# A change to a kernel

A Trainium2 kernel in raw Bass. Each change is traced through the code before it is run; then its result is given, and at the end why.

## The inputs

From the reference program:

~~~python
D_MODEL = 1024
BATCH = 1
SEQ = 256
DEPTH = 2
MEM_LEN = 256
MIX_WIDTH = D_MODEL
NSA_WIDTH = MIX_WIDTH // 2
POOL_WIDTH = MIX_WIDTH - NSA_WIDTH
HEAD_DIM = 64
N_HEADS = NSA_WIDTH // HEAD_DIM
N_KV_HEADS = 2
GROUP = N_HEADS // N_KV_HEADS
KV_WIDTH = N_KV_HEADS * HEAD_DIM
ROPE_DIM = HEAD_DIM // 4
ROPE_THETA = 500000.0
CMP_LEN = 32
CMP_STRIDE = 16
CMP_HIDDEN = 256
SEL_BLOCK = 64
SEL_TOP_N = 16
N_LOCAL_BLOCKS = 2
WINDOW = 512
Q_BLOCK = 128
N_BRANCH = 3
POOL_WINDOWS = (2, 4, 8, 16)
N_POOL_GROUPS = len(POOL_WINDOWS)
POOL_GROUP = POOL_WIDTH // N_POOL_GROUPS
IN_WIDTH = NSA_WIDTH + 6 * KV_WIDTH + N_HEADS * N_BRANCH + POOL_WIDTH
X_HEADS = 4
X_HEAD_DIM = D_MODEL // X_HEADS
D_FF = 2816
N_EXPERTS = 8
TOP_K = 2
D_FF_EXPERT = 3584
N_DENSE = (DEPTH + 1) // 2
N_MOE = DEPTH // 2
EPS = 1e-6
kernel_name = "hybrid_nsa_pool_moe_block"
~~~

The reference program's inputs, by name, type and shape:

~~~text
x: float32 [1, 256, 1024]
mem: float32 [1, 256, 1024]
norm_mix: float32 [2, 1024]
w_in: float32 [2, 1024, 1816]
cmp_pe_k: float32 [2, 32, 64]
cmp_w1_k: float32 [2, 2048, 256]
cmp_b1_k: float32 [2, 256]
cmp_w2_k: float32 [2, 256, 64]
cmp_pe_v: float32 [2, 32, 64]
cmp_w1_v: float32 [2, 2048, 256]
cmp_b1_v: float32 [2, 256]
cmp_w2_v: float32 [2, 256, 64]
w_pool: float32 [2, 4, 128, 128]
pool_scale: float32 [2, 512]
w_out: float32 [2, 1024, 1024]
norm_x: float32 [2, 1024]
norm_mem: float32 [2, 1024]
wq_x: float32 [2, 1024, 1024]
wk_x: float32 [2, 1024, 1024]
wv_x: float32 [2, 1024, 1024]
wo_x: float32 [2, 1024, 1024]
norm_ffn: float32 [2, 1024]
ffn_wg: float32 [1, 1024, 2816]
ffn_wu: float32 [1, 1024, 2816]
ffn_wd: float32 [1, 2816, 1024]
moe_router: float32 [1, 1024, 8]
moe_wg: float32 [1, 8, 1024, 3584]
moe_wu: float32 [1, 8, 1024, 3584]
moe_wd: float32 [1, 8, 3584, 1024]
norm_final: float32 [1024]
~~~

## The kernel

This version passes the check below. Parts that the changes do not touch are left out, as marked.

~~~python
from contextlib import ExitStack
import numpy as np
import concourse.bass as bass
from concourse import mybir
F32 = mybir.dt.float32
F32R = mybir.dt.float32r
BF16 = mybir.dt.bfloat16
I32 = mybir.dt.int32
ALU = mybir.AluOpType
ACT = mybir.ActivationFunctionType
AX = mybir.AxisListType.X
P = 128
DEPTH, SEQ, D = 2, 256, 1024
NT = SEQ // P
KD = D // P
HEADS, HD, GRP = 8, 64, 4
NSA_W, POOL_W, IN_W = 512, 512, 1816
# ... lines 18 to 22 left out
E, MOE_STEP, MOE_STEPS = 8, 512, 7
CAP = 96
PIECE = 32
RING = 7
HALF = 3 * P
SMALL_CAP, QUART = 64, 256
SMALL_AT = (1, 3)
LAST_STATIC, N_SMALL = 5, 4
RANK_OF_ITEM = (0, 4, 1, 5, 2, 3)
DOWN_SLOT = (0, 1, 2, 0, 1, 2, 1)
NCOL = 17
# ... lines 34 to 43 left out
SMALL_W = _o
CONST = {}
_o = 0
for _n, _w in (("band", 4 * 384), ("ident", 128), ("below", 128), ("iota", 128), ("jlt", 64), ("cos", 32), ("sin", 32),
               ("cmp_mask", 128), ("causal", 256)):
# ... lines 49 to 55 stand in the diff
PER_LAYER = (LAYER_SPLITS + FF_FILLS[0], LAYER_SPLITS + FF_FILLS[1])
MOE_FILLS = (LAYER_SPLITS + PER_LAYER[0], LAYER_SPLITS + PER_LAYER[1], FF_FILLS[2])
MOE_USED = FF_FILLS
def build(nc, x_d, mem_d, wl_d, wf_d, wm_d, small_d, const_d, router_d, gfin_d, out_d):
    ctx = ExitStack()
    with ctx:
        base = 16512
        def at(name, off, shape, dt=F32):
            return nc.alloc_sbuf_tensor_at(name, [P] + shape, dt, offset=base + off)
        def sem(name):
            return ctx.enter_context(nc.semaphore(name))
        K = 1024
# ... lines 68 to 92 left out
        C = 192 * K
        small = at("small", C, [SMALL_W])
        const = at("const", C + 3360, [CONST_KEEP])
        o = C + 3360 + 4 * CONST_KEEP
        router = at("router", o, [KD, E]); o += 256
        ident_bf = at("ident_bf", o, [P], BF16); o += 256
        causal_bf = at("causal_bf", o, [256], BF16); o += 512
# ... lines 100 to 136 stand in the diff
        keys = at("keys", 28 * K, [NT, NCOL])
        combs = at("combs", 28 * K + 256, [NT, NCOL])
        items_i = at("items_i", 28 * K + 512, [NCOL + 2], I32)
        items_f = at("items_f", 28 * K + 640, [NCOL + 2])
        gfin = at("gfin", 24 * K, [D])
        xT = at("xT", 32 * K, [KD, SEQ])
        router_g = at("router_g", 40 * K, [KD, E])
        id_tmp = at("id_tmp", 41 * K, [P])
# ... lines 145 to 148 left out
        PS = ctx.enter_context(nc.psum_tensor("PS", [P, 8, 512], F32))
        def bank(i):
            return PS[:, i, :]
        def cst(n, a=0, b=None):
            off, w = CONST[n]
            return const[:, off + a:off + (w if b is None else b)]
# ... lines 155 to 157 left out
        ident = cst("ident")
        f32 = lambda ap: ap.bitcast(F32)
        def part(row, q):
            return row.rearrange("p (h q n) -> p q h n", h=2, q=2)[:, q]
# ... lines 162 to 173 left out
        w_used = [sem(f"w_used{i}") for i in range(3)]
# ... lines 175 to 197 left out
        x_half, f_ssq, f_ms, f_rstd = sem("x_half"), sem("f_ssq"), sem("f_ms"), sem("f_rstd")
# ... lines 199 to 202 left out
        xs_half, fT_done, fn_hi, fn_lo = sem("xs_half"), sem("fT_done"), sem("fn_hi"), sem("fn_lo")
        router_ready, lg_done, rv, r_exp, pos_done, items_ready = (sem("router_ready"), sem("lg_done"), sem("rv"), sem("r_exp"),
                                                                   sem("pos_done"), sem("items_ready"))
        xT_act, xT_dve, member_ready, gt_ready = sem("xT_act"), sem("xT_dve"), sem("member_ready"), sem("gt_ready")
# ... lines 207 to 209 left out
        oh_ready, gath_done, e_ready = sem("oh_ready"), sem("gath_done"), sem("e_ready")
        mt_done, ma_done = sem("mt_done"), sem("ma_done")
        md_moved = sem("md_moved")
# ... lines 213 to 220 stand in the diff
        def unit_probs(u):
            return (probs[0][:], probs[1][:], probs[0][:, 0:1024], probs[0][:, 1024:2048])[u]
        block = ctx.enter_context(nc.Block())
        @block.sync
        def _(sp):
            xr = x_d.rearrange("(t p) d -> p t d", p=P)
            i0, i1 = CONST["ident"][0], CONST["ident"][0] + P
# ... lines 228 to 242 left out
            for l in range(DEPTH):
# ... lines 244 to 256 left out
                if l < 1:
# ... lines 258 to 285 left out
                    sp.wait_ge(w_used[2], FF_FILLS[2])
# ... lines 287 to 291 left out
            def load_up(e, p):
                sp.dma_start(ring[p % RING][:].rearrange("p k n -> p (k n)"),
                             wm_d[bass.ds(e, 1), p // 2, p % 2, :, :].rearrange("o p n -> p (o n)")).then_inc(ring_in[p % RING], 16)
            def load_item(it, e, e_before, first=False, last=False):
                for p in range(RING if first else 0, 2 * MOE_STEPS):
                    kind = (p - RING) % 2
                    if last and p in (10, 12):
                        sp.wait_ge(w_used[2], it * MOE_STEPS + (MOE_USED[2] + (p - 10) // 2 + 1))
                        load_down(e, 3 + (p - 10) // 2)
# ... lines 301 to 308 stand in the diff
                        load_down(e_before, 5)
                    if p == 4:
                        sp.wait_ge(w_used[2], it * MOE_STEPS + (MOE_USED[2] - 2))
                        load_down(e_before, 6)
                        load_down(e, 0)
                    if p == 8 and not first:
                        sp.wait_ge(w_used[2], it * MOE_STEPS + MOE_USED[2])
                        load_down(e, 1)
                        load_down(e, 2)
                    if p in (10, 12) and not last:
                        sp.wait_ge(w_used[2], it * MOE_STEPS + (MOE_USED[2] + (p - 10) // 2 + 1))
# ... lines 320 to 337 left out
            n_items = sp.value_load(items_i[0:1, NCOL:NCOL + 1], min_val=E, max_val=2 * E)
            n_large = sp.value_load(items_i[0:1, NCOL + 1:NCOL + 2], min_val=E - N_SMALL, max_val=2 * E - N_SMALL)
            n_last = n_large + (N_SMALL - 1)
# ... lines 341 to 344 left out
            last = sp.value_load(items_i[0:1, bass.ds(n_last, 1)], min_val=0, max_val=E - 1)
# ... lines 346 to 351 left out
            for i, (t, hf) in enumerate(((0, 0), (0, 1), (1, 1))):
                sp.wait_ge(first_ready, i + 1)
                sp.dma_start(part(out_d[t * P:(t + 1) * P, :], hf), part(xs[:, t, :], hf)).then_inc(out_done, 16)
            sp.wait_ge(out_done, 16 * 2 * NT)
        @block.gpsimd
        def _(pool):
            pool.dma_start(small[:, 0:32], small_d[0, :, 0:32]).then_inc(gain_in, 16)
            pool.memset(stat[:, 2:4], -0.5).then_inc(consts_ready, 1)
            pool.memset(v_bd[:], 0.0).then_inc(consts_ready, 1)
            pool.wait_ge(consts_ready, 2)
            pool.wait_ge(second_in, 16)
            pool.dma_start(small[:, 32:SMALL_W], small_d[0, :, 32:SMALL_W]).then_inc(small_in, 16)
# ... lines 364 to 366 left out
            for l in range(DEPTH):
# ... lines 368 to 376 left out
                    pool.wait_ge(f_ms, l * 4 + 2 * t + 2)
                    nc.gpsimd.tensor_tensor(stat[:, 6 + t:7 + t], stat[:, 4 + t:5 + t], stat[:, 2:3], ALU.pow).then_inc(f_rstd, 1)
                if l < DEPTH - 1:
# ... lines 380 to 418 stand in the diff
                nc.gpsimd.tensor_tensor(part(xs[:, t, :], 0), part(x[:, t, :], 0), part(gfin[:], 0), ALU.mult).then_inc(xs_half, 1)
            pool.wait_ge(f_ms, DEPTH * 4 + 2)
            nc.gpsimd.tensor_tensor(stat[:, 6:8], stat[:, 4:6], stat[:, 2:4], ALU.pow).then_inc(f_rstd, 1)
        @block.scalar
        def _(act):
            def hi(slot, loads, n=4096, raw=None):
                act.wait_ge(w_in_ring[slot], loads * 16)
                nc.scalar.activation(whi[slot][:, 0:n], (raw or stage[slot])[:, 0:n], ACT.Copy).then_inc(w_hi[slot], 1)
            def squares(src, ready=None):
                for t in range(NT):
                    if ready is not None:
                        act.wait_ge(x_ready, ready + (t + 1))
# ... lines 431 to 676 left out
            def normed(t):
                act.wait_ge(f_rstd, NT + t + 1)
                nc.scalar.activation(x_normed[:, t, :], x[:, t, :], ACT.Copy, scale=stat[:, 6 + t:7 + t]).then_inc(fn_hi, 1)
# ... lines 680 to 684 left out
            nc.scalar.activation(xT[:, :, 0:P], PS[:, 0:2, :].rearrange("p b (k t) -> p (b k) t", k=4), ACT.Copy).then_inc(xT_act, 1)
            normed(0)
            half_square(1, 1, 1)
# ... lines 688 to 696 stand in the diff
                    return
                nc.scalar.activation(down_rows[0:CAP, :, 0:HALF], PS[0:CAP, 2:4, 0:HALF], ACT.Copy, scale=gate_slot[0:CAP, :])
                nc.scalar.activation(rows_raw[CAP:P], PS[CAP:P, 2:4, 0:HALF], ACT.Copy).then_inc(md_hi, 1)
                act.wait_ge(md_hi, n_read)
                for t in range(3):
                    act.dma_start(down_rows[t * PIECE:(t + 1) * PIECE, :, HALF:512], rows_raw[CAP:P, :, t * P:(t + 1) * P]).then_inc(md_moved, 16)
            def rest_of(n_moved):
                act.wait_ge(md_moved, n_moved)
                nc.scalar.activation(down_rows[0:CAP, :, HALF:512], down_rows[0:CAP, :, HALF:512], ACT.Copy, scale=gate_slot[0:CAP, :]).then_inc(md_hi, 1)
            def last_half(steps, hf):
                act.wait_ge(w_used[0], steps + (MOE_USED[0] + hf + 1))
                nc.scalar.activation(down_last[:, hf, :], bank(2 + hf)[:, 0:QUART], ACT.Copy).then_inc(md_hi, 2 - hf)
            def last_square(hf, t):
                act.wait_ge(x_half, DEPTH * 4 + 2 * hf + t + 1)
                nc.scalar.activation(part(junk[:, t, :], hf), part(x[:, t, :], hf), ACT.Square,
                                     accum_out=stat[:, 64 + 2 * hf + t:65 + 2 * hf + t]).then_inc(f_ssq, 1)
            def turned(n, small):
# ... lines 714 to 720 stand in the diff
                    begin = first and s == 0
                    if s == 0:
                        for b in range(2):
                            act.wait_ge(gath_done, it * 2 + (b + 1))
                            for k in range(4 * b, 4 * b + 4):
                                ins = nc.scalar.activation(e_in[:, k, 0:slots], bank(6 + b)[:, (k % 4) * P:(k % 4) * P + slots], ACT.Copy,
                                                           scale=sml("g_ffn", k, k + 1))
                            ins.then_inc(e_ready, 1)
                    if begin:
                        act.wait_ge(rv, RV_DIF)
# ... lines 731 to 739 stand in the diff
                    nc.scalar.activation(hid_tok[:, 0, 0:cols], bank(0)[:, 0:cols], ACT.Silu).then_inc(f_silu, 1)
                    if s == 1 and not first and not small_before:
                        rest_of(n_moved)
            item(0, False, False, first=True)
# ... lines 744 to 763 stand in the diff
                for t in range(NT):
                    last_square(hf, t)
            act.wait_ge(xs_half, 2 * NT + 2)
            act.wait_ge(f_rstd, DEPTH * NT + 1)
            nc.scalar.activation(part(xs[:, 1, :], 0), part(xs[:, 1, :], 0), ACT.Copy, scale=stat[:, 7:8]).then_inc(fin_ready, 1)
            act.wait_ge(fin_ready, 1)
            act.dma_start(part(out_d[P:2 * P, :], 0), part(xs[:, 1, :], 0)).then_inc(out_done, 16)
        @block.tensor
        def _(pe):
            mm = nc.tensor.matmul
# ... lines 774 to 800 left out
            def scores(l, u, br, tt):
# ... lines 802 to 804 left out
                for b in range(nb):
                    hb = 512 // nk
                    rows = mask.unsqueeze(1).to_broadcast([P, hb, nk])
                    mm(bank(b0 + b).rearrange("p (h n) -> p h n", h=hb), ident_bf[:], rows, start=True, stop=False,
                       skip_group_check=True)
                for i in range(HEADS):
                    h = (i % 2) * GRP + i // 2
                    rows, c = head(h)
                    b, o_ = divmod((i // 4 * 4 + i % 2 * 2 + i % 4 // 2 if u < 2 else h) * nk, 512)
# ... lines 814 to 868 left out
            def mix_part(l, c, t, ks, done=True):
                wh, wl = weights(c % 2, ZW)
                tok = slice(t * P, (t + 1) * P)
# ... lines 872 to 907 left out
            for l in range(DEPTH):
# ... lines 909 to 1115 left out
                if l < 1:
# ... lines 1117 to 1130 left out
                    def up(kind, t, first=False):
# ... lines 1132 to 1139 left out
                        for n in range(2):
                            for k in range(KD):
                                if first and kind == 0 and n == 0 and k % 4 == 0:
                                    pe.wait_ge(fn_lo, 2 + k // 4 + 1)
                                cols = slice(n * P, (n + 1) * P)
                                ins = pair_product(bank(2 * kind + n).rearrange("p (a n) -> p a n", a=2), wh[:, k, cols], wl[:, k, cols], pairB, k)
                        ins.then_inc(w_used[slot], 1)
                    def down(t, first=False, last=False):
# ... lines 1148 to 1154 left out
                        for tt in range(NT):
                            tok = slice(tt * P, (tt + 1) * P)
                            for hf in range(2):
                                cols = slice(hf * 512, (hf + 1) * 512)
# ... lines 1159 to 1196 left out
            pe.wait_ge(x_half, 7)
# ... lines 1198 to 1201 left out
            pe.wait_ge(x_half, 8)
# ... lines 1203 to 1211 left out
            mm(bank(4)[:, 24:32], ones_bf[:], member_bf[:, 0:E], start=False, stop=True, skip_group_check=True).then_inc(pos_done, 1)
            mm(bank(5)[:, 32:40], ones_bf[:], member_bf[:, 0:E], start=True, stop=False)
            mm(bank(5)[:, 32:40], ones_bf[:], member_bf[:, E:2 * E], start=False, stop=True).then_inc(pos_done, 1)
            keep_busy(6, 11)
            def gather(it, slots):
                pe.wait_ge(oh_ready, it + 1)
                for k in range(KD):
                    out, cols = bank(6 + k // 4)[:, (k % 4) * P:(k % 4) * P + slots], slice(k * P, (k + 1) * P)
                    for t in range(NT):
# ... lines 1221 to 1230 stand in the diff
                    ins = nc.tensor.transpose(bank(4)[:, c * P:(c + 1) * P], hid_tok[:, 1, c * P:(c + 1) * P], ident)
                ins.then_inc(mt_done, 1)
            def down_half(s, hf, start, stop):
                w, cols = down_ring[DOWN_SLOT[s]], hf * 512
                for c in range(4):
                    for t in range(3):
                        a = a_T[:, c * P + t * PIECE:c * P + (t + 1) * PIECE] if c < 3 else a_T[:, t * P + CAP:(t + 1) * P]
# ... lines 1238 to 1244 left out
            def down_small(s, q, start, stop, w=None):
                w = down_ring[DOWN_SLOT[s]] if w is None else w
                for i, (c, hh) in enumerate(((0, 0), (0, 1), (1, 0), (1, 1))):
                    for h in range(2):
                        for t in range(2):
                            rows, a0 = h * SMALL_CAP + t * PIECE, c * P + hh * SMALL_CAP + t * PIECE
# ... lines 1251 to 1266 left out
            def up_e(it, s, kind, first, small):
# ... lines 1268 to 1273 left out
                if not (first and s == 0):
                    pe.wait_ge(f_mul if kind else f_silu, n + FF_STEPS)
                w = ring[r]
                for k in range(KD):
                    if kind == 0 and s == 0 and k % 4 == 0:
                        pe.wait_ge(e_ready, it * 2 + (k // 4 + 1))
                    if small:
                        for h in range(2):
                            for t in range(2):
                                rows, toks = h * SMALL_CAP + t * PIECE, slice(t * PIECE, (t + 1) * PIECE)
# ... lines 1284 to 1286 left out
                    for t in range(3):
                        rows = slice(t * PIECE, (t + 1) * PIECE)
                        mm(bank(kind)[rows, 0:3 * P], e_in[:, k, rows], w[:, k, 0:3 * P], start=(k == 0), stop=(k == KD - 1),
                           skip_group_check=True)
                    for t in range(3):
                        ins = mm(bank(kind)[CAP:P, t * P:(t + 1) * P], e_in[:, k, t * PIECE:(t + 1) * PIECE], w[:, k, 3 * P:4 * P],
                                 start=(k == 0 and t == 0), stop=(k == KD - 1), skip_group_check=True)
                ins.then_inc(w_used[kind], 1)
            def item(it, small, small_before, n_read=None, first=False, last=False, slots_next=CAP):
                for s in range(MOE_STEPS):
                    n = it * MOE_STEPS + s
# ... lines 1298 to 1325 stand in the diff
                        pe.wait_ge(ma_done, steps)
                    down_small(6, hf, False, True, down_end[1]).then_inc(w_used[0], 1)
                def last_rows(hf):
                    pe.wait_ge(md_hi, n_items * 2 + hf)
                    for tt in range(NT):
                        for h in range(2):
                            rows = slice(h * SMALL_CAP, (h + 1) * SMALL_CAP)
                            ins = mm(bank(last_bank(hf, tt) + h)[:, 0:QUART], onehot_T[rows, tt * P:(tt + 1) * P], down_last[rows, hf, :],
                                     start=True, stop=True, skip_group_check=True)
# ... lines 1335 to 1341 stand in the diff
            gather(0, CAP)
            item(0, False, False, first=True, slots_next=SMALL_CAP)
            for it in range(1, LAST_STATIC):
                item(it, it in SMALL_AT, it - 1 in SMALL_AT, it * 2 - 1, slots_next=SMALL_CAP if it + 1 in SMALL_AT else CAP)
            pe.wait_ge(items_ready, 1)
            n_items = pe.value_load(items_i[0:1, NCOL:NCOL + 1], min_val=E, max_val=2 * E)
            with pe.If(n_items == E):
# ... lines 1349 to 1355 stand in the diff
                n_end = n_large + (N_SMALL - 2)
                with pe.Fori(LAST_STATIC, n_end) as it:
# ... lines 1358 to 1364 stand in the diff
            def lo(slot, fill, n=4096, raw=None):
                dve.wait_ge(w_hi[slot], fill)
                V.tensor_tensor(wlo[slot][:, 0:n], (raw or stage[slot])[:, 0:n], f32(whi[slot][:, 0:n]), ALU.subtract).then_inc(w_lo[slot], 1)
            def lo_layer(l, s):
                lo(s % 2, l * PER_LAYER[s % 2] + (s // 2 + 1), KD * ZW if s < 4 else 4096, third if s == 2 else None)
            def both_parts(b):
                return PS[:, b:b + 2, :].rearrange("p b (a n) -> p b n a", a=2)
            def norm_scale(src, n):
                dve.wait_ge(ssq_done, n)
                V.tensor_scalar(stat[:, 4:6], stat[:, 0:2], 1.0 / D, EPS, ALU.mult, ALU.add).then_inc(ms_done, 1)
# ... lines 1375 to 1444 left out
            def mix_lo(t, h, nth):
                dve.wait_ge(m_hi, nth)
                for k in range(4 * h, 4 * h + 4):
                    tok = slice(t * P, (t + 1) * P)
# ... lines 1449 to 1472 left out
            for l in range(DEPTH):
# ... lines 1474 to 1657 left out
                if l < 1:
# ... lines 1659 to 1665 left out
                    def norm_tile(t):
                        for h in range(2):
                            dve.wait_ge(fn_hi, 2 * t + h + 1)
                            for k in range(4 * h, 4 * h + 4):
                                tok = slice(t * P, (t + 1) * P)
# ... lines 1671 to 1724 left out
                    def mix_ms(t):
                        dve.wait_ge(m_ssq, NT + 2 * t + 1)
                        V.tensor_scalar(stat[:, 68 + t:69 + t], stat[:, 64 + 2 * t:65 + 2 * t], 1.0 / D, EPS, ALU.mult, ALU.add).then_inc(m_ms, 1)
# ... lines 1728 to 1745 left out
            def step(ins):
                ins.then_inc(rv, 1)
                n_rv[0] += 1
                dve.wait_ge(rv, n_rv[0])
            cross_add(1, 0, 0)
            dve.wait_ge(router_in, 16)
# ... lines 1752 to 1762 stand in the diff
            cross_add(1, 1, 0)
            first_ms(1, 1)
# ... lines 1765 to 1791 left out
            dve.wait_ge(pos_done, 1)
# ... lines 1793 to 1795 left out
            def first_onehots():
                for t in range(NT):
                    ins = V.tensor_scalar(onehot[:, t, 0:CAP], cst("iota", 0, CAP), 1.0, keys[:, t, 0:1], ALU.add, ALU.is_equal)
                return ins
            def onehots(it, nth):
                V.scalar_tensor_tensor(out=slot_row[:], in0=slot_step[:], scalar=is_small[:, bass.ds(it, 1)], in1=slot_large[:], op0=ALU.mult, op1=ALU.add) \
# ... lines 1802 to 1820 stand in the diff
            step(V.tensor_tensor(rt[:, 208:224], rt[:, 176:192], rt[:, 0:16], ALU.mult))
            V.tensor_reduce(v1, w0, AX, ALU.add)
            step(V.tensor_reduce(v2, w1_, AX, ALU.add))
# ... lines 1824 to 1835 stand in the diff
                step(V.reciprocal(g1, gsum))
                step(V.tensor_tensor(g2, g1, ex, ALU.mult))
# ... lines 1838 to 1844 stand in the diff
            along = lambda v: v.unsqueeze(1).to_broadcast([P, E, E])
            across = lambda v: v.unsqueeze(2).to_broadcast([P, E, E])
            rank, short, ov, ov3 = rt[:, 768:776], rt[:, 776:784], rt[:, 288:296], rt[:, 640:648]
            n_over, wanted = rt[:, 320:321], rt[:, 784:784 + len(RANK_OF_ITEM)]
            def order_of_experts():
                dve.wait_ge(pos_done, 2)
# ... lines 1851 to 1866 left out
            def items_of_experts():
# ... lines 1868 to 1912 left out
                step(V.tensor_tensor(tmp7, mine, iota8.unsqueeze(1).to_broadcast([P, n_st, E]), ALU.mult))
                V.tensor_reduce(items_f[:, n_st:n_st + E], tmp, AX, ALU.add)
                V.tensor_reduce(items_f[:, 0:n_st], tmp7, AX, ALU.add)
                V.memset(is_small[:], 0.0)
                V.tensor_scalar(items_f[:, NCOL:NCOL + 1], n_all, float(E), None, ALU.add)
                step(V.tensor_scalar(items_f[:, NCOL + 1:NCOL + 2], n_all, float(E - N_SMALL), None, ALU.add))
                V.tensor_copy(items_i[:], items_f[:])
# ... lines 1920 to 1942 stand in the diff
                    if first and s == 0:
                        rest_of_routing()
# ... lines 1945 to 1990 stand in the diff
            V.tensor_scalar(stat[:, 68:70], stat[:, 64:66], 1.0 / D, EPS, ALU.mult, ALU.add).then_inc(f_ms, 1)
            dve.wait_ge(gfin_in, 16)
            def last_gain(t):
                dve.wait_ge(x_half, DEPTH * 4 + 2 + t + 1)
                V.tensor_tensor(part(xs[:, t, :], 1), part(x[:, t, :], 1), part(gfin[:], 1), ALU.mult).then_inc(x_half, 1)
# ... lines 1996 to 2003 left out
            V.tensor_scalar(part(xs[:, 0, :], 0), part(xs[:, 0, :], 0), stat[:, 6:7], None, ALU.mult).then_inc(first_ready, 1)
            dve.wait_ge(x_half, DEPTH * 4 + 6)
            V.tensor_scalar(part(xs[:, 0, :], 1), part(xs[:, 0, :], 1), stat[:, 6:7], None, ALU.mult).then_inc(first_ready, 1)
            V.tensor_scalar(part(xs[:, 1, :], 1), part(xs[:, 1, :], 1), stat[:, 7:8], None, ALU.mult).then_inc(first_ready, 1)
def layouts(inputs):
# ... lines 2009 to 2013 left out
    cols = np.concatenate([q, kv(2), kv(4), kv(0), kv(1), kv(3), kv(5), np.arange(o2, o3), np.arange(o3, IN_W)])
# ... lines 2015 to 2035 left out
    small = np.zeros((DEPTH, P, SMALL_W), f)
    def put(n, v):
        o, w = SMALL[n]
        small[:, :, o:o + w] = v.reshape(DEPTH, P, w)
# ... lines 2040 to 2051 left out
def constants():
    f = np.float32
    c = np.zeros((P, CONST_W), f)
    def put(n, v):
        o, w = CONST[n]
        c[:, o:o + w] = np.broadcast_to(v, (P, w))
# ... lines 2058 to 2069 left out
    tok = np.arange(SEQ).reshape(NT, P)
# ... lines 2071 to 2094 left out
~~~

## The check

Each version is built for the chip and then run in the instruction-level simulator with its race detector on. The run must end, and the outputs must be finite and agree with the reference within bounds. A version can fail by a data race, a semaphore race, a deadlock, NaN or inf, wrong values, a read of memory that it has not written, or a refusal by the build. The simulator fills memory that was never written with NaN and refuses most reads of bytes that still belong to an earlier tile.

## Change 1, to the kernel above

~~~diff
--- before.py
+++ after.py
@@ -49,7 +49,7 @@
     CONST[_n] = (_o, _w)
     _o += _w
 CONST_W = _o
-RV_DIF = 18
+RV_DIF = 15
 CONST_KEEP = CONST["causal"][0]
 LAYER_SPLITS = 7
 FF_FILLS = (FF_STEPS - 1, FF_STEPS, FF_STEPS + 1)
@@ -100,37 +100,28 @@
         stat = at("stat", o, [80]); o += 320
         gates = at("gates", o, [NT, 24]); o += 192
         k_cmp_T = at("k_cmp_T", o, [16]); o += 64
-        v_bd = at("v_bd", o, [2, 256]); o += 2048
+        v_bd = at("v_bd", o, [2, 256]); v_bd_at = o; o += 2048
         fold = at("fold", o, [2, 32]); o += 256
         hid = at("hid", T + 48384, [2, 2, 2 * N_CMP])
         hid_pre = z[:, 0, 0:256]
-        MOE = 32 * K
-        hid_tok = at("hid_tok", MOE, [2, 3 * P])
-        a_T = at("a_T", MOE + 4096, [3 * P])
-        down_rows, rows_raw = at("down_rows", MOE + 8192, [2, 512]), at("rows_raw", MOE + 12288, [2, HALF])
+        hid_tok = at("hid_tok", 20 * K, [2, 3 * P])
+        a_T = at("a_T", v_bd_at, [3 * P])
+        down_rows, rows_raw = at("down_rows", 8 * K, [2, 512]), at("rows_raw", 12 * K, [2, HALF])
         down_ring = [at(f"down{i}", T + i * 16 * K, [4, D]) for i in range(3)]
         down_end = [at(f"down_end{i}", o_, [4, D]) for i, o_ in enumerate((48 * K, 96 * K))]
-        down_last = at("down_last", MOE + 8192, [2, QUART])
+        down_last = at("down_last", 20 * K, [2, QUART])
         onehot, onehot_T = at("onehot", 29 * K + 512, [NT, P], F32R), at("onehot_T", 30 * K + 512, [SEQ])
         x_normed = at("x_normed", C + 1312, [NT, D])
-        slot_large, slot_step, slot_row = (at(n, 20 * K + 512 * i, [P]) for i, n in enumerate(("slot_large", "slot_step", "slot_row")))
-        is_small, tok_times, row_base, row_used = (at(n, 22 * K + 96 * i, [NCOL])
-                                                   for i, n in enumerate(("is_small", "tok_times", "row_base", "row_used")))
-        upper = at("upper", 22 * K + 512, [1])
-        sums = nc.dram_tensor("sums", (SEQ + P, D), F32, kind="Internal").ap()
-        info_tok = at("info_tok", 28 * K + 768, [NT, 4])
-        info_next = at("info_next", 28 * K + 800, [4])
-        row_f = at("row_f", 28 * K + 832, [1])
-        put_next, put_now = (at(n, 28 * K + 896 + 32 * i, [1], I32) for i, n in enumerate(("put_next", "put_now")))
-        pool_step = at("pool_step", 28 * K + 992, [1])
-        tok_id, spare, spare_neg = stat[:, 72:74], stat[:, 74:75], stat[:, 75:76]
+        slot_large, slot_step, slot_row = (at(n, o_, [P]) for n, o_ in (("slot_large", C + 160), ("slot_step", C + 672), ("slot_row", 23 * K)))
+        is_small = at("is_small", 23 * K + 512, [NCOL])
+        gate_tok = at("gate_tok", 28 * K + 768, [NT])
         gate_slot = stat[:, 62:63]
         rstd_mix = stat[:, 70:72]
         f_sil, f_act = at("f_sil", 16 * K, [512]), at("f_act", 18 * K, [512])
         f_hi, f_lo = at("f_hi", 20 * K, [2, SEQ], F32R), at("f_lo", 22 * K, [2, SEQ], F32R)
         f_hi_last, f_lo_last = at("f_hi_last", 24 * K, [2, SEQ], F32R), at("f_lo_last", 26 * K, [2, SEQ], F32R)
         e_in = at("e_in", 16 * K, [KD, P])
-        ring = [at(f"ring{i}", o_, [KD, MOE_STEP]) for i, o_ in enumerate((48 * K, 96 * K, 64 * K, 80 * K, 112 * K, 128 * K, 0))]
+        ring = [at(f"ring{i}", o_, [KD, MOE_STEP]) for i, o_ in enumerate((48 * K, 96 * K, 64 * K, 80 * K, 112 * K, 128 * K, 32 * K))]
         p_cmp = at("p_cmp", T + 18688, [16, 32])
         l_cmp = at("l_cmp", T + 47360, [16, 16])
         rt = at("rt", 24 * K, [1024])
@@ -213,8 +204,8 @@
         md_hi, ohT_done, ohT_ready, sc_done = sem("md_hi"), sem("ohT_done"), sem("ohT_ready"), sem("sc_done")
         slot_done = sem("slot_done")
         exp_table, s_half, nm_half, exps_half = sem("exp_table"), sem("s_half"), sem("nm_half"), sem("exps_half")
-        fin_ready, put_done, sums_in = sem("fin_ready"), sem("put_done"), sem("sums_in")
-        info_done, put_ready, row_done = sem("info_done"), sem("put_ready"), sem("row_done")
+        fin_ready, scat_done, scat_added = sem("fin_ready"), sem("scat_done"), sem("scat_added")
+        gate_ready = sem("gate_ready")
         first_ready = sem("first_ready")
         att_steps = [(0, 0), (0, 1), (1, 0), (1, 1), None, (2, 0), (3, 0)]
         units = [(0, 1), (1, 1), (0, 0), (1, 0)]
@@ -301,8 +292,7 @@
                     sp.wait_ge(w_used[kind], it * MOE_STEPS + ((p - RING) // 2 + 1 + MOE_USED[kind]))
                     load_up(e, p)
                     if first and p == 8:
-                        sp.wait_ge(fn_hi, 2 * NT + NT)
-                        sp.wait_ge(put_done, 32)
+                        sp.wait_ge(pos_done, 2)
                         load_up(e, 6)
                     if p == 0:
                         sp.wait_ge(w_used[2], it * MOE_STEPS + (MOE_USED[2] - 4))
@@ -380,39 +370,8 @@
                     pool.wait_ge(fn_hi, 4)
                     pool.wait_ge(fn_lo, 4)
                     pool.dma_start(small[:], small_d[l + 1]).then_inc(small_in, 16)
-            pool.wait_ge(x_half, 8)
-            for t in range(NT):
-                pool.dma_start(sums[t * P:(t + 1) * P, :], x[:, t, :]).then_inc(put_done, 16)
-            def put(it, small_before):
-                pool.drain()
-                pool.wait_ge(md_hi, it * 2)
-                pool.wait_ge(put_ready, it)
-                pool.wait_ge(put_done, it * 16 + 16)
-                nc.gpsimd.tensor_tensor(pool_step[:], stat[:, 2:3], stat[:, 3:4], ALU.mult)
-                if small_before:
-                    pool.indirect_dma_start(out=sums.rearrange("r (h n) -> (r h) n", h=2), out_offset=bass.IndirectOffsetOnAxis(ap=put_now[:], axis=0),
-                                            in_=down_rows[:, 0, :], in_offset=None, compute_op=ALU.add).then_inc(put_done, 16)
-                else:
-                    pool.indirect_dma_start(out=sums, out_offset=bass.IndirectOffsetOnAxis(ap=put_now[0:CAP, :], axis=0),
-                                            in_=down_rows[0:CAP].rearrange("p b n -> p (b n)"), in_offset=None,
-                                            compute_op=ALU.add).then_inc(put_done, 16)
             pool.wait_ge(items_ready, 1)
             pool.dma_start(gfin[:], gfin_d.partition_broadcast(P)).then_inc(gfin_in, 16)
-            n_items = pool.value_load(items_i[0:1, NCOL:NCOL + 1], min_val=E, max_val=2 * E)
-            for it in range(1, LAST_STATIC):
-                put(it, it - 1 in SMALL_AT)
-            n_large = pool.value_load(items_i[0:1, NCOL + 1:NCOL + 2], min_val=E - N_SMALL, max_val=2 * E - N_SMALL)
-            n_last = n_large + (N_SMALL - 1)
-            n_end = n_large + (N_SMALL - 2)
-            with pool.Fori(LAST_STATIC, n_end) as it:
-                put(it, False)
-            put(n_end, False)
-            put(n_last, True)
-            pool.drain()
-            pool.wait_ge(put_done, n_items * 16 + 16)
-            pool.wait_ge(w_used[1], n_items * MOE_STEPS + MOE_USED[1])
-            nc.gpsimd.tensor_tensor(pool_step[:], stat[:, 2:3], stat[:, 3:4], ALU.mult)
-            pool.dma_start(x[:], sums[0:SEQ, :].rearrange("(t p) d -> p t d", p=P)).then_inc(sums_in, 16)
             pool.wait_ge(gfin_in, 16)
             for t in range(NT):
                 pool.wait_ge(x_half, DEPTH * 4 + t + 1)
@@ -688,9 +647,10 @@
             act.wait_ge(fT_done, 7)
             nc.scalar.activation(xT[:, 0:4, P:2 * P], bank(2).rearrange("p (k t) -> p k t", k=4), ACT.Copy).then_inc(xT_act, 1)
             normed(1)
-            def rows_of(it, small_before, n_read):
-                act.wait_ge(put_ready, it)
-                act.wait_ge(put_done, it * 16 + 16)
+            def rows_of(it, small_before, n_read, n_scat):
+                act.wait_ge(gate_ready, it)
+                if n_scat is not None:
+                    act.wait_ge(scat_done, n_scat)
                 if small_before:
                     nc.scalar.activation(down_rows[:, 0, :].rearrange("p (q n) -> p q n", q=2), PS[:, 2:4, 0:QUART], ACT.Copy,
                                          scale=gate_slot).then_inc(md_hi, 2)
@@ -714,7 +674,7 @@
                 cols = QUART if small else HALF
                 act.wait_ge(mt_done, n)
                 nc.scalar.activation(a_T[:, 0:cols], bank(4)[:, 0:cols], ACT.Copy).then_inc(ma_done, 1)
-            def item(it, small, small_before, n_read=None, n_moved=None, first=False):
+            def item(it, small, small_before, n_read=None, n_moved=None, first=False, n_scat=None, last=False):
                 cols, slots = (QUART, SMALL_CAP) if small else (HALF, CAP)
                 for s in range(MOE_STEPS):
                     n = it * MOE_STEPS + s
@@ -731,9 +691,14 @@
                         nc.scalar.activation(rt[:, 260:262], rt[:, 258:260], ACT.Exp).then_inc(r_exp, 1)
                     else:
                         turned(n, small if s else small_before)
+                        if s == 5:
+                            if not last:
+                                act.wait_ge(gate_ready, it + 1)
+                            act.wait_ge(ohT_done, it + 1)
+                            nc.scalar.activation(onehot_T[:], bank(5)[:, P:P + SEQ], ACT.Copy).then_inc(ohT_ready, 1)
                         if s == 1 and not first:
                             act.wait_ge(w_used[2], it * MOE_STEPS + MOE_USED[2])
-                            rows_of(it, small_before, n_read)
+                            rows_of(it, small_before, n_read, n_scat)
                     act.wait_ge(w_used[0], n + (MOE_USED[0] + 1))
                     if not begin:
                         act.wait_ge(f_mul, n + FF_STEPS)
@@ -744,20 +709,17 @@
             act.wait_ge(items_ready, 1)
             n_items = act.value_load(items_i[0:1, NCOL:NCOL + 1], min_val=E, max_val=2 * E)
             for it in range(1, LAST_STATIC):
-                item(it, it in SMALL_AT, it - 1 in SMALL_AT, it * 2 - 1, 48 * sum(i not in SMALL_AT for i in range(it)))
+                item(it, it in SMALL_AT, it - 1 in SMALL_AT, it * 2 - 1, 48 * sum(i not in SMALL_AT for i in range(it)),
+                     n_scat=2 * (it - 1) if it > 1 else None)
             n_large = act.value_load(items_i[0:1, NCOL + 1:NCOL + 2], min_val=E - N_SMALL, max_val=2 * E - N_SMALL)
             n_last = n_large + (N_SMALL - 1)
             n_end = n_large + (N_SMALL - 2)
             with act.Fori(LAST_STATIC, n_end) as it:
-                item(it, False, False, it * 2 - 1, (it - len(SMALL_AT)) * 48)
-            item(n_end, True, False, n_large * 2 + 3, n_large * 48)
-            item(n_last, True, True, n_large * 2 + 5)
+                item(it, False, False, it * 2 - 1, (it - len(SMALL_AT)) * 48, n_scat=it * 2 - 2)
+            item(n_end, True, False, n_large * 2 + 3, n_large * 48, n_scat=n_large * 2 + 2)
+            item(n_last, True, True, n_large * 2 + 5, n_scat=n_large * 2 + 4, last=True)
             steps = n_items * MOE_STEPS
             turned(steps, True)
-            act.wait_ge(ohT_done, 1)
-            nc.scalar.activation(onehot_T[:], bank(5)[:, 0:SEQ], ACT.Copy).then_inc(ohT_ready, 1)
-            act.wait_ge(put_ready, n_items)
-            act.wait_ge(put_done, n_items * 16 + 16)
             for hf in range(2):
                 last_half(steps, hf)
             for hf in range(2):
@@ -1221,10 +1183,28 @@
                         ins = mm(out, x_normed[:, t, cols], f32(onehot[:, t, 0:slots]), start=(t == 0), stop=(t == NT - 1))
                     if k % 4 == 3:
                         ins.then_inc(gath_done, 1)
-            def info(cols):
+            def slots_turned(it, last):
+                pe.wait_ge(gt_ready, it + 1)
+                if not last:
+                    for t in range(NT):
+                        mm(bank(5)[:, 0:1], f32(onehot[:, t, :]), gate_tok[:, t:t + 1], start=(t == 0), stop=(t == NT - 1))
                 for t in range(NT):
-                    ins = mm(bank(5)[:, cols], f32(onehot[:, t, :]), info_tok[:, t, cols], start=(t == 0), stop=(t == NT - 1))
-                ins.then_inc(info_done, 1)
+                    ins = nc.tensor.transpose(bank(5)[:, (t + 1) * P:(t + 2) * P], f32(onehot[:, t, :]), ident)
+                ins.then_inc(ohT_done, 1)
+            def scatter(it, t, small_before, n_added):
+                if t == 0:
+                    pe.wait_ge(md_hi, it * 2)
+                    pe.wait_ge(ohT_ready, it)
+                else:
+                    pe.wait_ge(scat_added, n_added)
+                tok = slice(t * P, (t + 1) * P)
+                for h in range(2):
+                    if small_before:
+                        rows = slice(h * SMALL_CAP, (h + 1) * SMALL_CAP)
+                        ins = mm(bank(6 + h), onehot_T[rows, tok], down_rows[rows, 0, :], start=True, stop=True)
+                    else:
+                        ins = mm(bank(6 + h), onehot_T[0:CAP, tok], down_rows[0:CAP, h, :], start=True, stop=True)
+                ins.then_inc(scat_done, 1)
             def turn(n, small):
                 pe.wait_ge(f_mul, n + (FF_STEPS + 1))
                 for c in range(2 if small else 3):
@@ -1298,28 +1278,21 @@
                     begin = first and s == 0
                     for kind in range(2):
                         up_e(it, s, kind, first, small)
-                    if begin:
-                        pe.wait_ge(gt_ready, 1)
-                        info(slice(0, 3))
+                    if s in (3, 4) and not first:
+                        scatter(it, s - 3, small_before, n_read)
+                    if s == 4:
+                        slots_turned(it, last)
                     if s == MOE_STEPS - 1 and not last:
+                        if not first:
+                            pe.wait_ge(scat_added, it * 2)
                         gather(it + 1, slots_next)
                     if not begin:
                         if s == 1 and not first:
                             pe.wait_ge(md_hi, n_read)
                         down_e(it if s else it - 1, (s - 1) % MOE_STEPS, n - 1, small if s else small_before, last)
                     turn(n, small)
-                    if first and s == 1:
-                        pe.wait_ge(gt_ready, 2)
-                        info(slice(3, 4))
-                    if s == 3:
-                        pe.wait_ge(oh_ready, it + 2)
-                        info(slice(0, 4))
-            def tail(n_items):
+            def tail(n_items, n_added):
                 steps = n_items * MOE_STEPS
-                pe.wait_ge(oh_ready, n_items + 2)
-                for t in range(NT):
-                    ins = nc.tensor.transpose(bank(5)[:, t * P:(t + 1) * P], f32(onehot[:, t, :]), ident)
-                ins.then_inc(ohT_done, 1)
                 def last_down(hf):
                     if hf == 0:
                         pe.wait_ge(end_landed[1], end_count[1])
@@ -1335,7 +1308,8 @@
                         ins.then_inc(sc_done, 1)
                 last_down(0)
                 last_down(1)
-                pe.wait_ge(ohT_ready, 1)
+                pe.wait_ge(ohT_ready, n_items)
+                pe.wait_ge(scat_added, n_added)
                 for hf in range(2):
                     last_rows(hf)
             pe.wait_ge(fn_hi, NT + 2 * NT)
@@ -1349,7 +1323,7 @@
                 item(LAST_STATIC, False, False, LAST_STATIC * 2 - 1, slots_next=SMALL_CAP)
                 item(E - 2, True, False, E * 2 - 5, slots_next=SMALL_CAP)
                 item(E - 1, True, True, E * 2 - 3, last=True)
-                tail(E)
+                tail(E, 2 * E - 2)
             with pe.If(n_items > E):
                 n_large = pe.value_load(items_i[0:1, NCOL + 1:NCOL + 2], min_val=E - N_SMALL, max_val=2 * E - N_SMALL)
                 n_last = n_large + (N_SMALL - 1)
@@ -1358,7 +1332,7 @@
                     item(it, False, False, it * 2 - 1)
                 item(n_end, True, False, n_large * 2 + 3, slots_next=SMALL_CAP)
                 item(n_last, True, True, n_large * 2 + 5, last=True)
-                tail(n_items)
+                tail(n_items, n_large * 2 + 6)
         @block.vector
         def _(dve):
             V = nc.vector
@@ -1752,11 +1726,6 @@
             V.tensor_copy(below_bf[:], cst("below"))
             V.memset(ones_bf[:], 1.0)
             V.tensor_tensor(router_g[:], router[:], sml("g_ffn").unsqueeze(2).to_broadcast([P, KD, E]), ALU.mult).then_inc(router_ready, 1)
-            step(V.tensor_tensor(id_tmp[:], ident, cst("iota"), ALU.mult))
-            step(V.tensor_reduce(tok_id[:, 0:1], id_tmp[:], AX, ALU.add))
-            V.tensor_scalar(tok_id[:, 1:2], tok_id[:, 0:1], float(P), None, ALU.add)
-            V.tensor_scalar(spare, tok_id[:, 0:1], float(SEQ), None, ALU.add)
-            step(V.tensor_scalar(spare_neg, tok_id[:, 0:1], -1.0, -float(SEQ), ALU.mult, ALU.add))
             cross_add(1, 0, 1)
             first_ms(1, 0)
             second_ms(1, 0)
@@ -1802,19 +1771,14 @@
                     .then_inc(slot_done, 1)
                 dve.wait_ge(slot_done, nth)
                 for t in range(NT):
-                    V.tensor_scalar(onehot[:, t, :], slot_row[:], keys[:, t, bass.ds(it, 1)], None, ALU.is_equal)
-                V.tensor_scalar(info_tok[:, :, 2], tok_id, tok_times[:, bass.ds(it, 1)], None, ALU.mult)
-            def first_slots():
-                V.scalar_tensor_tensor(out=row_f[:], in0=info_next[:, 1:2], scalar=spare_neg, in1=info_next[:, 0:1], op0=ALU.mult, op1=ALU.add) \
-                    .then_inc(row_done, 1)
-            def slots_of(it):
-                V.scalar_tensor_tensor(out=row_f[:], in0=info_next[:, 1:2], scalar=row_used[:, bass.ds(it, 1)], in1=info_next[:, 2:3],
-                                       op0=ALU.mult, op1=ALU.add).then_inc(row_done, 1)
-            def gate_of(it, ready=None):
-                V.tensor_copy(info_tok[:, :, 3:4], combs[:, :, bass.ds(it, 1)]).then_inc(ready or gt_ready, 1)
+                    ins = V.tensor_scalar(onehot[:, t, :], slot_row[:], keys[:, t, bass.ds(it, 1)], None, ALU.is_equal)
+                ins.then_inc(oh_ready, 1)
+            def gate_of(it):
+                V.tensor_copy(gate_tok[:].unsqueeze(2), combs[:, :, bass.ds(it, 1)]).then_inc(gt_ready, 1)
+            def add_rows(n, t):
+                dve.wait_ge(scat_done, n)
+                V.tensor_tensor(x[:, t, :], x[:, t, :], PS[:, 6:8, :].rearrange("p b n -> p (b n)"), ALU.add).then_inc(scat_added, 1)
             first_onehots().then_inc(oh_ready, 1)
-            V.tensor_copy(info_tok[:, :, 0], tok_id)
-            V.memset(info_tok[:, :, 1:3], 1.0).then_inc(gt_ready, 1)
             V.tensor_scalar(rt[:, 160:176], rt[:, 144:160], 0.0, None, ALU.is_equal)
             step(V.tensor_scalar(rt[:, 176:192], rt[:, 144:160], 1.0, None, ALU.is_equal))
             V.tensor_tensor(rt[:, 192:208], rt[:, 160:176], rt[:, 0:16], ALU.mult)
@@ -1824,12 +1788,6 @@
             step(V.tensor_tensor(dif, v2, v1, ALU.subtract))
             assert n_rv[0] == RV_DIF
             def rest_of_routing():
-                dve.wait_ge(info_done, 1)
-                V.tensor_copy(info_next[:, 0:3], bank(5)[:, 0:3]).then_inc(row_done, 1)
-                dve.wait_ge(row_done, 1)
-                first_slots()
-                dve.wait_ge(row_done, 2)
-                V.tensor_scalar(put_now[:], row_f[:], spare, None, ALU.add)
                 dve.wait_ge(r_exp, 1)
                 gsum, g1, g2 = rt[:, 264:266], rt[:, 266:268], rt[:, 268:270]
                 step(V.tensor_scalar(gsum, ex, 1.0, None, ALU.add))
@@ -1838,7 +1796,6 @@
                 V.tensor_tensor(w0, m0, g1.unsqueeze(2).to_broadcast([P, NT, E]), ALU.mult)
                 step(V.tensor_tensor(w1_, m1, g2.unsqueeze(2).to_broadcast([P, NT, E]), ALU.mult))
                 step(V.tensor_tensor(combs[:, :, 0:E], w0, w1_, ALU.add))
-                gate_of(0)
             def square(c):
                 return rt[:, c:c + 64].rearrange("p (j e) -> p j e", e=E)
             iota8 = cst("iota", 0, E)
@@ -1920,23 +1877,17 @@
                 for i in SMALL_AT:
                     V.memset(is_small[:, i:i + 1], 1.0)
                 V.tensor_copy(is_small[:, n_st:n_st + E], both)
-                V.tensor_scalar(upper[:], tok_id[:, 0:1], float(SMALL_CAP) - 0.5, None, ALU.is_gt)
                 V.tensor_scalar(slot_large[:, 0:CAP], cst("iota", 0, CAP), 1.0, None, ALU.add)
                 V.memset(slot_large[:, CAP:P], -4.0 * SEQ)
                 V.memset(slot_step[:, 0:SMALL_CAP], 0.0)
                 V.memset(slot_step[:, SMALL_CAP:CAP], -float(SMALL_CAP))
-                step(V.tensor_scalar(slot_step[:, CAP:P], cst("iota", CAP, P), 4.0 * SEQ + 1 - SMALL_CAP, None, ALU.add))
-                V.tensor_scalar(tok_times[:], is_small[:], 1.0, None, ALU.add)
-                step(V.tensor_scalar(row_base[:], is_small[:], float(SEQ), None, ALU.mult))
-                step(V.tensor_scalar(row_base[:], row_base[:], spare, None, ALU.add))
-                V.scalar_tensor_tensor(out=row_used[:], in0=is_small[:], scalar=upper[:], in1=row_base[:], op0=ALU.mult, op1=ALU.subtract) \
-                    .then_inc(items_ready, 1)
+                V.tensor_scalar(slot_step[:, CAP:P], cst("iota", CAP, P), 4.0 * SEQ + 1 - SMALL_CAP, None, ALU.add).then_inc(items_ready, 1)
                 dve.wait_ge(items_ready, 1)
             def multiply(n, cols):
                 dve.wait_ge(f_silu, n + (FF_STEPS + 1))
                 dve.wait_ge(w_used[1], n + (MOE_USED[1] + 1))
                 V.tensor_tensor(hid_tok[:, 1, 0:cols], bank(1)[:, 0:cols], hid_tok[:, 0, 0:cols], ALU.mult).then_inc(f_mul, 1)
-            def item(it, small, first=False):
+            def item(it, small, n_scat=None, first=False, last=False):
                 for s in range(MOE_STEPS):
                     n = it * MOE_STEPS + s
                     multiply(n, QUART if small else HALF)
@@ -1945,46 +1896,34 @@
                         order_of_experts()
                     if first and s == 1:
                         items_of_experts()
-                    if first and s == 2:
-                        dve.wait_ge(info_done, 2)
-                        V.tensor_copy(gate_slot, bank(5)[:, 3:4]).then_inc(put_ready, 1)
-                    if s == 2:
+                    if s == 3:
                         if not first:
-                            dve.wait_ge(put_done, it * 16 + 32)
-                            V.tensor_copy(put_now[:], put_next[:])
-                            V.tensor_copy(gate_slot, info_next[:, 3:4]).then_inc(put_ready, 1)
-                        dve.wait_ge(info_done, it + 2)
-                        onehots(it + 1, it + 1)
-                        gate_of(it + 1, oh_ready)
+                            add_rows(n_scat, 0)
+                        gate_of(it)
                     if s == 4:
-                        dve.wait_ge(info_done, it + 3)
-                        V.tensor_copy(info_next[:], bank(5)[:, 0:4]).then_inc(row_done, 1)
-                        dve.wait_ge(row_done, it * 2 + 3)
-                        slots_of(it + 1)
-                        dve.wait_ge(row_done, it * 2 + 4)
-                        V.tensor_scalar(put_next[:], row_f[:], row_base[:, bass.ds(it + 1, 1)], None, ALU.add)
+                        if not first:
+                            add_rows(it * 2, 1)
+                        if not last:
+                            dve.wait_ge(ohT_done, it + 1)
+                            V.tensor_copy(gate_slot, bank(5)[:, 0:1]).then_inc(gate_ready, 1)
+                            onehots(it + 1, it + 1)
             item(0, False, first=True)
             for it in range(1, LAST_STATIC):
-                item(it, it in SMALL_AT)
+                item(it, it in SMALL_AT, it * 2 - 1)
             n_items = dve.value_load(items_i[0:1, NCOL:NCOL + 1], min_val=E, max_val=2 * E)
             n_large = dve.value_load(items_i[0:1, NCOL + 1:NCOL + 2], min_val=E - N_SMALL, max_val=2 * E - N_SMALL)
             n_last = n_large + (N_SMALL - 1)
             n_end = n_large + (N_SMALL - 2)
             with dve.Fori(LAST_STATIC, n_end) as it:
-                item(it, False)
-            item(n_end, True)
-            item(n_last, True)
-            dve.wait_ge(put_done, n_items * 16 + 16)
-            onehots(n_last, n_items + 1)
-            gate_of(n_last, oh_ready)
+                item(it, False, it * 2 - 1)
+            item(n_end, True, n_large * 2 + 3)
+            item(n_last, True, n_large * 2 + 5, last=True)
             def last_add(hf):
                 for t in range(NT):
                     dve.wait_ge(sc_done, 4 + (2 * hf + t + 1))
                     V.scalar_tensor_tensor(out=part(x[:, t, :], hf), in0=PS[:, last_bank(hf, t):last_bank(hf, t) + 2, 0:QUART],
-                                           scalar=info_tok[:, t, 3:4], in1=part(x[:, t, :], hf),
+                                           scalar=gate_tok[:, t:t + 1], in1=part(x[:, t, :], hf),
                                            op0=ALU.mult, op1=ALU.add).then_inc(x_half, 1)
-            dve.wait_ge(sums_in, 16)
-            dve.wait_ge(oh_ready, n_items + 2)
             for hf in range(2):
                 last_add(hf)
             dve.wait_ge(f_ssq, DEPTH * 4 + NT)
~~~

### Trace

1. Hunks in order.
- `RV_DIF` goes from 18 to 15.
- Memory moves: `hid_tok` to 20K, `a_T` to `v_bd_at`, `down_rows` to 8K, `rows_raw` to 12K, `down_last` to 20K, slot rows to C+160, C+672 and 23K, `ring[6]` from 0 to 32K. The `sums`, `info_*` and `put_*` names go; `gate_tok` comes.
- Semaphores `scat_done`, `scat_added` and `gate_ready` replace the put and info ones.
- SP: `load_up(e, 6)` now waits on `pos_done` 2.
- Pool: the whole indirect accumulate goes.
- ACT: `rows_of` waits change; `onehot_T` is copied at s==5.
- PE: `slots_turned` (bank 5) and `scatter` (banks 6 and 7).
- - DVE: identity-sum steps go; `gate_of` and the one-hots move; `add_rows` comes.

2. `RV_DIF`. The removed `step(` calls before `dif` are `id_tmp`, `tok_id` reduce and `spare_neg`: three. 18-3=15, which the assert `n_rv[0] == RV_DIF` confirms.

3. Sizes. `hid_tok` [2,384] fp32 is 3072 B: 20K to 23K. `slot_row` 23K to 23K+512, `is_small` 68 B at 23K+512, then `rt` at 24K to 28K. `e_in` is 16K to 20K. `down_rows` 4096 B is 8K to 12K; `rows_raw` 3072 B is 12K to 15K. `a_T` 1536 B fits the 2048 of `v_bd`. `ring[6]` takes 32K to 48K. `gate_tok` is 8 B at 28K+768, after `items_f` (28K+640+76) and below `onehot` at 29K+512. `down_last` 2048 B at 20K lies inside `hid_tok`. Nothing overlaps except intended reuses.

4. Does `x` live at 0 to 8K? `x` is [NT,D], 8 KiB; its placement stands in left-out lines. The old `ring[6]` at 0 to 16K was loaded after `put_done` 32, which is after `x` was copied to `sums`, and the old tail read `sums` back into `x`. So the old ring overlaid `x`, and the new version keeps `x` at 0 to 8K and uses 8K to 16K for rows. The bytes at 8K to 16K were probably `xs`; its address is not shown. `xs` is read for the transposes before `fT_done` and rewritten by pool after `x_half` DEPTH*4+t+1, in the tail. The `down_rows` writes in item 1 come long after, and the last scatter is ended before `x_half` moves.

5. `ring[6]` at 32K overlays `xT` (32K to 40K), `router_g` (40K, 256 B) and `id_tmp`. Readers are PE routing matmuls; `pos_done` 2 is incremented by PE matmuls after those, and matmuls complete in order. `xT` writers ACT and DVE precede their PE readers. Does any DVE read of `xT` remain? Those lines are left out; an `xT` split would feed PE and so precede `pos_done`. `fn_hi` 6 was dropped: it guarded ACT's and others' reads of `x` at 0, no longer in the ring. For `xT` and `router_g` this is closed by `sp.wait_ge(pos_done, 2)`.

6. `hid_tok` at 20K to 23K overlays `f_hi` and `f_lo`, and `gfin` at 24K overlays `rt`. `f_hi` at 20K is read by the dense down matmuls of PE. First `hid_tok` write is ACT's Silu of item 0 after `w_used[0]` for n=0, a PE increment later in program order than the dense down. The routing's `gath_done` also stands after. Closed.

7. `slot_large` at C+160 and `slot_step` at C+672 end at C+1184, inside `small` (3360 B) and below `x_normed` at C+1312. Both are written in `items_of_experts` at item 0 s=1. Who still reads `small`? ACT reads `sml("g_ffn", k, k+1)` for every item at s==0. If `g_ffn` lay in columns 40 to 296 it would be spoiled. SMALL's table is left out, but `small[:, 0:32]` is `gain_in`, loaded first, and `x_normed` already overlays everything from column 328 on. `g_ffn` must thus lie below 328; gains are KD=8 columns each, and 32 columns hold four gains. Column 40 is C+160, so the offset was chosen above 40 columns. No printed line contradicts it.

8. `a_T` in `v_bd`. `v_bd` serves the attention of both layers, ended before MoE by dependency through x. First write is ACT in `turned`, after PE `mt_done`. PE's attention reads precede. Closed.

9. Old `tok_times`, `put_now` and others: the readers go with them. `tok_id`, `spare` uses go too; the left-out parts of `items_of_experts` compute with iota, and a leftover name cannot be seen.

10. One-hot chain. Item 0 one-hots: `first_onehots().then_inc(oh_ready,1)`, value 1; gather(0) waits 1. These write columns 0 to CAP only, while `slots_turned` at item 0 s==4 reads `onehot[:, t, :]`, all 128 columns. Columns 96 to 127 for item 0: who writes them? Previously `info` at begin also read `f32(onehot[:, t, :])` with full width, before any `onehots` call, so the passing code had them written or reads old bytes. `onehot` at 29K+512, 1024 B; these bytes belong to earlier raw tensors (f_hi_last at 24K to 28K does not reach). The values land in `onehot_T` rows 96 to 127 and `bank(5)[:,0]` rows 96 to 127. Were they NaN, in the transpose of `onehot` as in_ with ident moving a NaN in column i stays in row i. In the scatter after item 0, `onehot_T[0:CAP, tok]` reads 96 rows only, and `gate_slot[0:CAP]` likewise. A left-out line (1793 to 1795 or near) may zero them; the same full read existed before at `info(slice(0, 3))`. Likely closed by such a line, as the passing code had the same full read.

11. `gate_of(it)` at s==3: `combs[:, :, it]` to `gate_tok`, `gt_ready` it+1. For item 0, combs come from the `step`s in rest_of_routing at s=0, through items_of_experts at s=1. For later items, combs columns are written in items_of_experts at item 0 s=1. WAR on `gate_tok`: PE read it in `slots_turned(it-1)`; DVE waited `ohT_done` it at item it-1 s==4. Last item: `gate_tok` is not read by PE but by `last_add`, with many waits between. Closed.

12. `slots_turned(it)` waits `gt_ready` it+1 and writes bank 5: column 0, then 128 to 383. The last increment, `ohT_done`, covers all. Bank 5 readers: DVE `gate_slot` after `ohT_done` it+1, ACT `onehot_T` copy. Both read bank 5 in the same quadrants; are they ordered? ACT waits `gate_ready` it+1 first when not last, and `gate_ready` is on DVE's copy. For last, DVE does not read. PE's next write to bank 5 is in item it+1 at s==4: it must follow ACT's copy. Between, PE `scatter(it+1, 0)` waits `ohT_ready` it+1, at s==3. Closed. For item 0, bank 5 was last read by DVE for the counts (columns 32 to 40) in `order_of_experts`, s=0 of item 0, before `gt_ready` 1 in DVE's order with DVE steps waited. The accumulation start clears only bits.

13. Does the `start` of the transpose clear bits of the finished gate column? It clears bits, not data; the group is over. Fine.

14. `onehots(it+1, it+1)` at s==4 overwrites `onehot` after `ohT_done` it+1, so PE's transposes and gather(it) (earlier on PE) are done. `oh_ready` becomes it+2; gather(it+1) waits `(it+1)+1`. `slot_done` nth = it+1: one increment per item, matching. `slot_row` rewritten with readers on DVE itself: item's earlier one-hots read it, many DVE ops ago, and `multiply` waits through PE and ACT, which needed `ins.then_inc(oh_ready, 1)`. That increments only on t=1; t=0 write completion rides on in-order DVE. For n_last: not called with last. For item index n_end: onehots(n_last). Good. Order of `gate_slot` WAR: ACT reads `gate_slot` in `rows_of(it)` at s==1 and `rest_of` at the end of s==1, DVE rewrites at s==4 of the same item. Is it ordered? At s==4 DVE passed `add_rows(it*2,1)` or `ohT_done`, PE after `md_hi` it*2, which includes the `rest_of` increment. `md_hi` counts: large gives 1 (`rows_raw`) + 1 (`rest_of`), small gives 2. So after item it, it*2. Closed.

15. Scatter. `scatter(it,0)` at s==3: waits `md_hi` it*2 and `ohT_ready` it. Banks 6 and 7: last used by gather(it), read by ACT into `e_in` with `e_ready` it*2+2, waited by PE in up_e at s=0. Then `scat_done` counts: item 1 gives 1, 2. DVE add_rows(it*2-1, 0) at s==3 gives `scat_added` 2it-1, then scatter(it,1) waits `n_added = n_read`. For it=1 `n_read`=it*2-1=1. For the middle it, 2it-1. For n_end = n_large+2: n_read n_large*2+3 = 2·n_end-1. For n_last=n_large+3: 2·n_last-1. Good. Gather(it+1) at s==6 waits `scat_added` it*2. Good.

16. Deadlock check: PE at s==3 of item it puts scatter after `up_e(3)`; DVE reaches s==3 add_rows after multiply(n), which needs `w_used[1]` at s=3, already issued by PE. PE s==4 up_e(4) waits `f_silu`, `f_mul` of the previous step, n-1: `pe.wait_ge(f_mul ..., n + FF_STEPS)`, so DVE's multiply at s=3, before add_rows. Then scatter(it,1) waits `scat_added` 2it-1, which DVE gives after `scat_done` 2it-1. Then slots_turned waits `gt_ready` it+1, on DVE s==3 after add_rows. DVE at s==4: multiply(n) needs ACT Silu of s=4 and up_e(4) of PE, both before; add_rows(2it,1); waits `ohT_done` it+1. ACT at s=5 first runs `turned(n)`, needing `mt_done` from PE's `turn` at s=4, after `slots_turned`; then `gate_ready` it+1 from DVE s==4. PE s=5: up_e(5) needs f_silu/f_mul of s=4, fine. No cycle.

17. ACT's `turned(n)` at s=5 is followed by the bank 5 copy, then Silu of s=5. PE down_e at s=5 waits `ma_done`; fine.

18. `rows_of` waits. `gate_ready` it is from DVE item it-1. `n_scat` for it=1 None; for it=2, 2*(2-1)=2: scatter of item 1 has finished reading `down_rows`. n_end: 2(n_large+2)-2 = n_large*2+2; n_last: n_large*2+4. Matches. The `down_rows` DMA pieces: HALF:512 of rows is written by ACT-queue DMA after the same waits. `rows_raw` rewrite against the earlier DMA: `rest_of(n_moved)` waited 48 per large item. Good.

19. The scatter operands. Small: `onehot_T[rows, tok]` with rows 0:64 or 64:128 and `down_rows[rows, 0, :]` 512 columns: bank 6+h holds half h. One-hot for small: `slot_row` = slot_large + slot_step·1: columns 0 to 63 are 1..64, columns 64 to 95 are 65..96-64=1..32, columns 96 to 127: -1024+iota+1024+1-64 = 33..64. So both halves repeat, as `rows` needs. The small scale: `gate_slot` covers 128 rows. `down_rows[:,0,:]` viewed as (q n) with PS[:, 2:4, 0:QUART]: row half h carries the 512 columns of h. Consistent with the last path, where `last_bank+h` takes rows of h.

20. K=96 matmul: `onehot_T[0:CAP]` starts at partition 0; legal. K=64 at partition 64 starts a row tile at 64. Are two row tiles writing one bank at once? h=0 writes bank 6, h=1 bank 7: distinct banks. The next token tile waits `scat_added`. fp32 operands, both F32: same dtype. The f32(onehot) with `gate_tok` F32 also agrees. Matmul output N=512 is one bank.

21. `add_rows`: one SBUF input and one PSUM input `PS[:, 6:8, :]` flattened to 1024, contiguous. Legal. It writes `x` in place. Does anything else touch `x` in MoE? `normed` reads x on ACT: `x_normed[:, t]` before gather(0) through `fn_hi`, waited by PE `fn_hi` NT+2*NT. Pool's first reading of `x` waits `x_half` DEPTH*4+t+1. `last_add` on DVE reads `x` after earlier DVE `add_rows` writes, with the `sc_done` wait: PE waits `scat_added` n_added before `last_rows`. tail n_added: E=8 items: 2*8-2=14 = items 1 to 7, 2 each. General: 2(n_large+3)=n_large*2+6. Agreed. The pairwise write-to-read ordering is therefore closed by `pe.wait_ge(scat_added, n_added)`.

22. Tail. `ohT_ready` n_items: item count n_items (0 to n_last), one each; n_items = n_last+1. `last_half` waits `w_used[0]` steps+…, writes `down_last` at 20K over `hid_tok`. Readers of `hid_tok` rows: PE's `turn` of the last step, before `last_down` on PE, so before `w_used[0]`. DVE's reading of `hid_tok[:,0]` preceded `f_mul`, waited by `turn`. ACT's `turned(steps)` also stands before. `md_hi` for last: n_items*2+hf waited, increments 2-hf: after n_last's rows md_hi = 2·(n_items-1); hf=0 adds 2 giving n_items*2, hf=1 gives +1. Good. The old tail wait `put_ready` goes.

23. `last_rows` banks: `last_bank` is left out; four pairs cover eight banks. Banks 2 and 3 hold `last_down` halves, covered by `pe.wait_ge(md_hi, n_items * 2 + hf)`. Bank 5 reader ACT is covered by `ohT_ready`, banks 6 and 7 by `scat_added`, bank 4 by `ma_done`, banks 0 and 1 by f_mul in `turn`.

24. gfin at 24K to 28K overlays `rt`. Pool loads after `items_ready` 1. Previously the same wait. `items_ready` is now on the `slot_step` write rather than after more steps. DVE reads of `rt` afterwards? `both`, `tmp` and `mine` reads precede the increment in order; `is_small[:, n_st:…]` copy of `both` is an earlier DVE instruction completed before the last under in-order completion. ACT's `rt` exp is earlier through `r_exp`. `keys` and `combs` are at 28K and not reached. `items_i` conversion also precedes.

25. Hazards on DVE: the `is_small` memset and the overwritten columns have a `step` between them, as before. `gate_of(0)` at s==3 comes after the combs `step`, which DVE waited for. `gate_tok` read in last_add: written at n_last s==3, followed by multiplies and waits. Pool no longer uses `stat[:, 2:4]` mid-way.

26. Fori and If: pe's E branch unrolls item(5), item(6), item(7) with n_reads 9, 11, 13; 2·5-1=9, 11, 13. Good. The other branch's `it` values as runtime expressions in `it * 2` are as used elsewhere. DVE passes `it*2-1` as `n_scat`.

27. Weighing. Every count was matched at first, middle and last trips, and the overlays close on printed waits. The riskiest new access is `ring[6]` at 32K with `slot_large` inside `small`; the first closes for `xT` and `router_g` on `sp.wait_ge(pos_done, 2)`, while the second rests on an unshown column table. The bank 5 double read closes on `act.wait_ge(gate_ready, it + 1)`. The forecast is a pass.

Verdict before the run: it passes the check (chance of passing: 77 in 100).

### Result

The version passed the check. It also gave the right result on a Trainium2 chip.

## Why change 1 passed

A near version failed with a data race:

~~~text
PsumBankConflict: PSUM bank conflict (core 0): DVE READ(PS) and the earlier PE WRITE(PS) both use PSUM bank 5, partitions 0-31, and nothing orders them: the earlier instruction is PE instruction #3917 and engine DVE is only synchronized with PE instructions through #3915.
Prior Instruction I-5512 :  PE Matmult out=[dt.float32@PS_set+2816:[[4096, 128], [1, 128]]] in=[dt.float32@const_85_set+1536:[[2176, 128], [1, 128]], dt.float32@onehot_105_set+128:[[256, 128], [1, 128]]] start_tensor_calc=True stop_tensor_calc=True is_transpose=True tile_size=(128, 128) tile_position=(0, 0)  update:S[ohT_done]++1
[cut]
~~~

From that version to this one:

~~~diff
--- before.py
+++ after.py
@@ -206,5 +206,5 @@
         exp_table, s_half, nm_half, exps_half = sem("exp_table"), sem("s_half"), sem("nm_half"), sem("exps_half")
         fin_ready, scat_done, scat_added = sem("fin_ready"), sem("scat_done"), sem("scat_added")
-        info_done, gate_ready = sem("info_done"), sem("gate_ready")
+        gate_ready = sem("gate_ready")
         first_ready = sem("first_ready")
         att_steps = [(0, 0), (0, 1), (1, 0), (1, 1), None, (2, 0), (3, 0)]
@@ -1188,6 +1188,5 @@
                 if not last:
                     for t in range(NT):
-                        ins = mm(bank(5)[:, 0:1], f32(onehot[:, t, :]), gate_tok[:, t:t + 1], start=(t == 0), stop=(t == NT - 1))
-                    ins.then_inc(info_done, 1)
+                        mm(bank(5)[:, 0:1], f32(onehot[:, t, :]), gate_tok[:, t:t + 1], start=(t == 0), stop=(t == NT - 1))
                 for t in range(NT):
                     ins = nc.tensor.transpose(bank(5)[:, (t + 1) * P:(t + 2) * P], f32(onehot[:, t, :]), ident)
@@ -1906,7 +1905,6 @@
                             add_rows(it * 2, 1)
                         if not last:
-                            dve.wait_ge(info_done, it + 1)
+                            dve.wait_ge(ohT_done, it + 1)
                             V.tensor_copy(gate_slot, bank(5)[:, 0:1]).then_inc(gate_ready, 1)
-                            dve.wait_ge(ohT_done, it + 1)
                             onehots(it + 1, it + 1)
             item(0, False, first=True)
~~~

The easiest place to break is bank 5 at s == 4. PE's `slots_turned` writes the gate into `bank(5)[:, 0:1]`, then two transposes into `bank(5)[:, (t + 1) * P:(t + 2) * P]`, columns 128 to 383 of the same bank. DVE reads column 0 as `gate_slot`.

`dve.wait_ge(ohT_done, it + 1)` now stands before that read, and `ohT_done` is incremented by the last transpose. The read therefore follows every bank 5 write of the item.

The near version incremented `info_done` on the gate matmul and put only that wait before the copy; the `ohT_done` wait came after it. Its gate value was complete, but the transposes could still be writing. The message names PE #3917, output at PS+2816: 2816 − 5 × 512 = column 256, the t = 1 transpose. DVE was synchronized only through #3915, likely the gate matmul with `info_done`.

The deciding rule, in the message and in the Trainium skill's PSUM page, is that two engines conflict by bank and 32-partition quadrant, even at disjoint columns. ACT's later read waits for `gate_ready`, and for the last item DVE does not read. The next PE write follows `ohT_ready`, waited for in `scatter`.

The trace in hindsight. The forecast was right. Step 12 decided it: it puts the `gate_slot` read "after `ohT_done` it+1" and says that this increment "covers all", which is exactly what the near version lacked. Step 27 ranks `ring[6]` and `slot_large` higher and cites only `gate_ready` for bank 5.

Step 10 is false in "`f_hi_last` at 24K to 28K": [2, SEQ] fp32 is 2048 B, so 24K to 26K, and `f_lo_last` fills 26K to 28K; neither reaches `onehot`. The other counts recompute correctly.

Steps 4, 5, 7, 17 and 23 lean on left-out lines or guesses: the placement of `x` and `xs`, leftover `xT` readers, the SMALL table, `down_e`'s wait, and `last_bank`. The pass settles these doubts for the checked run.

To carry over. When one engine reads a small result from a PSUM bank into which PE goes on writing other columns, check that the read waits for PE's last write to that bank and quadrant, not just for the matmul that made the value, or that PE's later writes there wait for the read.
